# A change to a kernel

A Trainium2 kernel in Tile. Each change is traced through the code before it is run; then its result is given, and at the end why.

## The inputs

From the reference program:

~~~python
D_MODEL = 1024
BATCH = 1
SEQ = 256
DEPTH = 2
D_CONV_A = 512
CONV_A_WIDTH = 3
D_CONV_B = 512
CONV_B_WIDTH = 31
N_HEADS = 16
HEAD_DIM = 64
D_ATTN = N_HEADS * HEAD_DIM
BLOCK_Q = 128
N_GROUPS = 4
EXPERTS_PER_GROUP = 8
N_EXPERTS = N_GROUPS * EXPERTS_PER_GROUP
TOP_K = 2
D_EXPERT = 512
ROW_CHUNK = 256
LN_EPS = 1e-5
DEEPNORM_ALPHA = (2 * DEPTH) ** 0.25
DEEPNORM_BETA = (8 * DEPTH) ** -0.25
N_EVEN = (DEPTH + 1) // 2
N_ODD = DEPTH // 2
D_IN_EVEN = 3 * D_CONV_A + 2 * D_CONV_B
D_MIX_EVEN = D_CONV_A + D_CONV_B
N_HEADS_2 = D_MODEL // HEAD_DIM
MOBA_HEADS = N_HEADS_2 // 2
DIL_HEADS = N_HEADS_2 - MOBA_HEADS
MOBA_BLOCK = 256
MOBA_TOPK = 3
MOBA_QCHUNK = 16
DIL_PAIRS = ((128, 1), (512, 4), (2048, 16))
DIL_BLOCK = 128
NSA_HEADS = N_HEADS_2
NSA_GROUPS = 4
NSA_HPG = NSA_HEADS // NSA_GROUPS
NSA_CMP_LEN = 32
NSA_CMP_STRIDE = 16
NSA_CMP_HIDDEN = 2 * HEAD_DIM
NSA_SEL_BLOCK = 64
NSA_SEL_TOPN = 16
NSA_WINDOW = 512
NSA_WIN_BLOCK = 128
NSA_QCHUNK = 32
def setup_inputs(seed=0):
    out = dict(first_inputs(seed))
    for name, value in second_inputs(seed + 1).items():
        if name != "x":
            out[name + "_2"] = value
    return out
def setup_inputs(seed=0):
    import zlib
    import numpy as np
    out = dict(_drawn_inputs(seed))
    spreads = {}
    factors = {'even_conv_b_bias': 4.733,
     'even_norm_b_b': 8.0,
     'router_group_b': 8.0,
     'router_expert_b': 7.54,
     'norm_mix_2': 8.0,
     'norm_ffn_2': 5.122,
     'norm_ple_2': 200.0,
     'qn_moba_2': 8.0,
     'kn_moba_2': 8.0,
     'qn_dil_2': 8.0,
     'kn_dil_2': 8.0,
     'qn_nsa_2': 8.0,
     'kn_cmp_2': 88.179,
     'kn_slc_2': 8.0,
     'kn_win_2': 8.0,
     'cmp_k_pos_2': 8.0,
     'cmp_k_b1_2': 64.0,
     'cmp_k_b2_2': 170.788,
     'cmp_v_pos_2': 23.47,
     'cmp_v_b1_2': 200.0,
     'cmp_v_b2_2': 64.0}
    for name, (base, spread) in spreads.items():
        noise = np.random.default_rng([zlib.crc32(name.encode()), seed]).standard_normal(out[name].shape)
        drawn = base * np.exp(spread * noise) if base else spread * noise
        out[name] = jnp.asarray(drawn.astype(out[name].dtype))
    for name, factor in factors.items():
        out[name] = (out[name] * factor).astype(out[name].dtype)
    return out
~~~

## The kernel

This version passes the check below. Parts that the changes do not touch are left out, as marked.

~~~python
import heapq
from collections import deque
from contextlib import ExitStack
import numpy as np
import concourse.bass as bass
import concourse.tile as tile
from concourse import mybir
from concourse._compat import with_exitstack
F32 = mybir.dt.float32
F32R = mybir.dt.float32r
BF = mybir.dt.bfloat16
I32 = mybir.dt.int32
AF = mybir.ActivationFunctionType
OP = mybir.AluOpType
AX = mybir.AxisListType
PSUM = bass.MemoryType.PSUM
DRAM = bass.MemoryType.DRAM
SEQ = 256
D = 1024
# ... lines 20 to 23 left out
CAP = 32
NE = 32
NF = 11
LN_MIX_G, LN_MIX_B, LN_FFN_G, LN_FFN_B, NORM = 0, 2, 4, 6, 8
# ... lines 28 to 49 left out
def tile_kernel(ctx: ExitStack, tc: tile.TileContext, A, out, first=0, last=9):
    nc = tc.nc
    V, S, G, T, Q = nc.vector, nc.scalar, nc.gpsimd, nc.tensor, nc.sync
    NA, NB, NC, ND = 7, 6, 4, 3
    const = ctx.enter_context(tc.tile_pool(name="const", bufs=1))
    sm = ctx.enter_context(tc.tile_pool(name="sm", bufs=2))
    wa = ctx.enter_context(tc.tile_pool(name="wa", bufs=NA))
    hl = ctx.enter_context(tc.tile_pool(name="hl", bufs=4))
# ... lines 58 to 60 left out
    def bank():
        return psum.tile([128, 512], F32, name="ps", tag="ps")
    items, halves = [], []
    def dense(view, kind):
# ... lines 65 to 72 left out
        elif kind == "feat":
# ... lines 74 to 76 left out
        elif kind == "gate":
# ... lines 78 to 90 left out
    stage_half = {}
    moe_items = {}
    for s in range(first, last + 1):
        stage_half[s] = len(halves)
# ... lines 95 to 102 left out
        elif s in (1, 3):
            moe_items[s] = len(items)
            for e in range(NE):
# ... lines 106 to 109 left out
        elif s == 2:
# ... lines 111 to 115 left out
        elif s == 4:
# ... lines 117 to 120 left out
        elif s in (5, 8):
# ... lines 122 to 127 left out
        elif s in (6, 9):
# ... lines 129 to 131 left out
        else:
            w = A["w_in_nsa_2"][0]
            for j, n in enumerate(("k", "v")):
# ... lines 135 to 143 left out
    block2 = min([i for i, h, c in halves[stage_half[4]:]], default=0) if 4 in stage_half else \
# ... lines 145 to 151 left out
    def usable(p, i):
# ... lines 153 to 156 left out
        return p == "b" or any(s in with_c and m <= i < m + 6 * NE for s, m in moe_items.items())
# ... lines 158 to 183 left out
    for i, sh, cut in halves:
        half_uses[i] = half_uses.get(i, 0) + 1
    here = [0]
    on_pool = [False]
    begun = set()
    def split_high(n):
        while high_at[0] < min(n, len(halves)):
            j = high_at[0]
            i, (k, m), cut = halves[j]
            src = cut(take(i))
            h = hl.tile([128, 1024], F32R, name="wh", tag="h")
            l = hl.tile([128, 1024], F32R, name="wl", tag="l")
            hv, lv = [t[:, :k * m].rearrange("p (k n) -> p k n", k=k) for t in (h, l)]
            S.activation(hv, src, AF.Copy)
            split_tiles[j] = (hv, lv, src)
            high_at[0] += 1
    def split_to(n):
        split_high(n)
        while split_at[0] < min(n, len(halves)):
            j = split_at[0]
            i = halves[j][0]
            hv, lv, src = split_tiles[j]
            eng = G if on_pool[0] else V
            eng.tensor_tensor(out=lv, in0=src, in1=hv.bitcast(F32), op=OP.subtract)
            split_tiles[j] = (hv, lv)
            half_uses[i] -= 1
            if not half_uses[i]:
                done(i)
            split_at[0] += 1
    def limit(n):
        for s in (1, 3):
            if s in moe_items and s not in begun:
                n = min(n, stage_half[s])
        return n
    def half(look=0):
        j = here[0]
        split_to(limit(j + 1 + look))
# ... lines 221 to 230 left out
    def tick():
# ... lines 232 to 234 left out
        split_to(limit(here[0] + 3))
# ... lines 236 to 239 left out
    x = const.tile([128, 2, D], F32, name="x")
# ... lines 241 to 256 left out
    ident = const.tile([128, 128], F32, name="ident")
    G.affine_select(ident, ones_t, [[-1, 128]], OP.is_equal, 0.0, base=0, channel_multiplier=1)
# ... lines 259 to 261 left out
    def vector_loads(vr):
        lo, hi = (0 if first < 4 else 8), (14 if last > 3 else 8)
        for j, n in enumerate(("ln_mix_g", "ln_mix_b", "ln_ffn_g", "ln_ffn_b", "norm_mix_2", "norm_ffn_2",
# ... lines 265 to 269 left out
        def go():
            ps = bank()
            for k in range(8):
                T.transpose(ps[:, k * 14:k * 14 + hi], vr[0:hi, k * 128:(k + 1) * 128], ident[:hi, :hi])
# ... lines 274 to 287 left out
    if last > 3:
# ... lines 289 to 291 left out
    def block2_consts(ta, tb):
# ... lines 293 to 296 left out
        for j, n in enumerate(("qn_moba_2", "qn_dil_2", "qn_nsa_2", "kn_moba_2", "kn_dil_2", "kn_cmp_2",
# ... lines 298 to 303 left out
        def go():
            ps = bank()
            T.transpose(ps[:, 0:8], qrows.rearrange("p a b -> p (a b)"), ident[:8, :8])
# ... lines 307 to 322 left out
    def warm(n):
        ps = bank()
        for _ in range(n if first < 4 else 0):
            T.matmul(ps, onesb, onesb[:, None, :].to_broadcast([128, 4, 128]), start=True, stop=True)
    def mm3(ps, lh, ll, rh, rl, start, stop, **kw):
        T.matmul(ps, lh, rh, start=start, stop=False, **kw)
        T.matmul(ps, lh, rl, start=False, stop=False, **kw)
        T.matmul(ps, ll, rh, start=False, stop=stop, **kw)
    def feat_unit(xh, xl, opening=False):
        ps = bank()
# ... lines 333 to 346 left out
        ps = bank()[:, 0:256]
# ... lines 348 to 351 left out
    def tok_unit(xh, xl):
        ps = bank()
        for kh in range(2):
            h, l = half()
            for c in range(2):
                s = slice(c * 128, (c + 1) * 128)
                for kk in range(4):
                    k = kh * 4 + kk
                    mm3(ps[:, c * 256:(c + 1) * 256], xh[:, k, s], xl[:, k, s], h[:, kk, :], l[:, kk, :],
                        k == 0 and c == 0, k == 7, skip_group_check=True)
# ... lines 362 to 365 left out
    def rstd(src, eps, scale, name):
        n = src.shape[1]
        t = sm.tile([128, n], F32, name=name + "e")
        V.tensor_scalar(t, src, scale, eps, op0=OP.mult, op1=OP.add)
        r = sm.tile([128, n], F32, name=name + "r")
# ... lines 371 to 382 left out
    class Rows:
        def __init__(self, c):
            self.c = c
            self.st = sm.tile([128, 2, 6], F32, name="lnst")
            self.src = [x[:, c, n * 512:(n + 1) * 512] for n in range(2)]
        def add(self, n, ps):
            v = self.src[n]
            V.scalar_tensor_tensor(v, v, ALPHA, ps, op0=OP.mult, op1=OP.add)
            V.bn_stats(self.st[:, n, :], v)
        def take(self, n, ps):
            self.src[n] = ps
            V.bn_stats(self.st[:, n, :], ps)
        def begin(self):
# ... lines 396 to 411 stand in the diff
        for i in range(4):
            k = 4 * kq + i
            T.transpose(ps[:, i * 128:(i + 1) * 128], v[:, k * 128:(k + 1) * 128], ident)
        return ps.rearrange("p (k t) -> p k t", k=4)
    def mixer_out(yh, yl, layer):
        acc = [[bank() for _ in range(2)] for _ in range(2)]
        for u in range(4):
            h, l = half()
            for c in range(2):
                s = slice(c * 128, (c + 1) * 128)
                for k in range(4):
                    mm3(acc[c][u // 2][:, (u % 2) * 256:(u % 2) * 256 + 256], yh[:, k, s], yl[:, k, s], h[:, k, :],
                        l[:, k, :], k == 0 and u % 2 == 0, False, skip_group_check=True)
            tick()
        drain()
        split_to(limit(here[0] + 4))
        hs = [half() for _ in range(4)]
        rows_ = [Rows(c) for c in range(2)]
        for c in range(2):
            s = slice(c * 128, (c + 1) * 128)
            for q, n in ((0, 0), (0, 1), (1, 0), (1, 1)) if not c else ((0, 0), (1, 0), (0, 1), (1, 1)):
                h, l = hs[2 * q + n]
                for i in range(2):
                    k = 4 + 2 * q + i
                    mm3(acc[c][n], yh[:, k, s], yl[:, k, s], h[:, i, :], l[:, i, :], False, k == 7,
                        skip_group_check=True)
                if q:
                    rows_[c].add(n, acc[c][n])
            rows_[c].begin()
            rows_[c].end(x[:, c, :])
        give_c(2 * layer + 1)
    def conv_mix():
        with tc.tile_pool(name="cm", bufs=1, reuse_waits="tile") as cp:
# ... lines 445 to 470 left out
            V.tensor_reduce(out=i4, in_=ident.rearrange("p (s f) -> p f s", s=4), axis=AX.X, op=OP.add)
            wv = cp.tile([128, 4, 4, 8], F32, name="wv")
            G.memset(wv, 0.0)
            for c in range(2):
                for kq in range(2):
                    v = turned(c, kq)
                    s = (slice(None), slice(4 * kq, 4 * kq + 4), slice(c * 128, (c + 1) * 128))
                    S.activation(xh[s], v, AF.Copy)
                    V.tensor_tensor(out=xl[s], in0=v, in1=xh[s].bitcast(F32), op=OP.subtract)
                split_to(c + 1)
            def vecs():
                ps = bank()
                for b in range(4):
                    T.transpose(ps[:, b * 37:(b + 1) * 37], fvr[:, b * 128:(b + 1) * 128], ident[:37, :37])
                V.tensor_copy(vec.rearrange("p a b -> p (a b)"), ps[:, :148])
            def tap_rows():
                for s in range(4):
                    n = 8 - s // 3
                    for c in range(4):
                        o, v = wv[32 * s:32 * s + 32, :, c, 0:n], vec[32 * c:32 * c + 32, :, 3 + s:4 + s + 4 * (n - 1):4]
                        if c % 2:
                            S.activation(o, v, AF.Copy)
                        else:
                            V.tensor_copy(o, v)
            def tap_diag(i):
                V.tensor_tensor(out=wd[i], in0=i4[:, None, :].to_broadcast([128, 64, 32]),
                                in1=wv[:, 2 * i:2 * i + 2].rearrange("p b c q -> p (b c q)")[:, :, None]
                                .to_broadcast([128, 64, 32]), op=OP.mult)
            def shifted():
                for b in range(2):
                    ps = [bank()[:, 0:28 + SEQ] for _ in range(4)]
                    for s in range(4):
                        for c in range(4):
                            f = slice(32 * c, 32 * c + 32)
                            T.matmul(ps[c][32 * s:32 * s + 32], ident[f, f], gp[f, b, s:s + 28 + SEQ], start=True,
                                     stop=True)
                    for c in range(4):
                        if c % 2:
                            S.activation(gs[:, b, c, :], ps[c], AF.Copy)
                        else:
                            V.tensor_copy(gs[:, b, c, :], ps[c])
            def conv(i):
# ... lines 513 to 518 left out
                for b in range(2):
                    S.activation(yb[:, 2 * i + b, :], ps[:, b * SEQ:(b + 1) * SEQ], AF.Identity,
                                 bias=vec[:, 2 * i + b, 34:35])
# ... lines 522 to 540 left out
            def b_sum():
# ... lines 542 to 544 left out
                for b in range(4):
                    V.tensor_tensor(out=yb[:, b, :], in0=yb[:, b, :], in1=m[:, :256], op=OP.subtract)
                    S.activation(sq[:, b, :], yb[:, b, :], AF.Square)
            def b_stats():
                p2 = bank()
                for b in range(4):
                    for c in range(2):
                        T.matmul(p2[:, c:c + 1], sq[:, b, c * 128:(c + 1) * 128], o512[:, 0:1],
                                 start=b == 0 and c == 0, stop=b == 3, skip_group_check=True)
                kept["r"] = rstd(p2[:, 0:2], LN_EPS, 1.0, "bn")
            def b_scale():
                sd = bank()
                rc = cp.tile([128, 2, 128], F32, name="rc", tag="sg")
                V.tensor_copy(rc, kept["r"][:, :, None].to_broadcast([128, 2, 128]))
                for c in range(2):
                    T.transpose(sd[:, c * 128:(c + 1) * 128], rc[:, c, :], ident)
                for b in range(4):
                    V.tensor_tensor(out=yb[:, b, :], in0=yb[:, b, :], in1=sd[:, 0:256], op=OP.mult)
                    S.activation(yb[:, b, :], yb[:, b, :], AF.Silu, scale=vec[:, b, 35:36], bias=vec[:, b, 36:37])
            def b_split(yh, yl):
                for b in range(0, 4, 2):
                    S.activation(yh[:, 4 + b:6 + b, :], yb[:, b:b + 2, :], AF.Copy)
                    V.tensor_tensor(out=yl[:, 4 + b:6 + b, :], in0=yb[:, b:b + 2, :],
                                    in1=yh[:, 4 + b:6 + b, :].bitcast(F32), op=OP.subtract)
            for i in range(2):
                pc = feat_unit(xh, xl)
                sc = cp.tile([128, 2, SEQ], F32, name="sc", tag="sg")
                S.activation(sc, pc.rearrange("p (a b) -> p a b", a=2), AF.Copy)
# ... lines 573 to 575 left out
                for b in range(2):
                    S.activation(ya[:, b, :], ap[:, b, 0:SEQ], AF.Copy, scale=vec[:, 2 * i + b, 0:1])
# ... lines 578 to 581 left out
                if not i:
                    conv(1)
                    yh, yl = take_c(2)
                    for n, f in enumerate((b_sum, b_stats, b_scale, lambda: b_split(yh, yl))):
                        later(n + 1, f)
                pb = feat_unit(xh, xl)
                s = slice(2 * i, 2 * i + 2)
                V.tensor_tensor(out=ya, in0=ya, in1=pb.rearrange("p (a b) -> p a b", a=2), op=OP.mult)
                S.activation(yh[:, s, :], ya, AF.Copy)
                V.tensor_tensor(out=yl[:, s, :], in0=ya, in1=yh[:, s, :].bitcast(F32), op=OP.subtract)
            give_c(1)
            mixer_out(yh, yl, 0)
    rt = {}
    def router_loads(layer):
        mp = rt["pool"]
# ... lines 597 to 602 left out
        def go():
# ... lines 604 to 609 left out
            V.tensor_tensor(out=rw, in0=rw, in1=fvec[:, :, g:g + 1].to_broadcast([128, 8, 36]), op=OP.mult)
            rt.update(rw=rw, lgc=lgc)
        return go
    def router(mp):
        rw = rt["rw"]
        xt = [hl.tile([128, 4, SEQ], F32, name="xt", tag="l") for _ in range(2)]
# ... lines 616 to 618 left out
        def logits(c):
            s = slice(c * 128, (c + 1) * 128)
            for kq in range(2):
                S.activation(xt[kq][:, :, s], turned(c, kq), AF.Copy)
            warm(2)
            T.matmul(lg[c], ones_t[0:1, :], rt["lgc"], start=True, stop=False)
# ... lines 625 to 632 left out
        dt = hl.tile([128, D], F32, name="dt", tag="l")
        dsp = dt[:, 0:512].rearrange("p (c e s) -> p c e s", c=2, e=8)
# ... lines 635 to 637 left out
        def choose(c, between=None):
            b = slice(c, c + 1)
# ... lines 640 to 642 left out
            V.tensor_tensor_reduce(out=em[:, c].rearrange("p (g e) -> p g e", g=4),
                                   in0=lg[c][:, 4:36].rearrange("p (g e) -> p g e", g=4),
                                   in1=pen[:, c, :, None].to_broadcast([128, 4, 8]), scale=1.0, scalar=-3e38,
                                   op0=OP.add, op1=OP.max, accum_out=m1[:, b])
            if between:
                between()
            largest(eq1[:, c], mx1[:, b], em[:, c], m1[:, b], 32)
            V.tensor_scalar(eq2[:, c], eq1[:, c], mx1[:, b], -3.0 * BIG, op0=OP.is_equal, op1=OP.mult)
            V.tensor_tensor_reduce(out=em[:, c], in0=em[:, c], in1=eq2[:, c], scale=1.0, scalar=-3e38, op0=OP.add,
# ... lines 652 to 655 left out
        def place(c):
            q = slice(c * 32, (c + 1) * 32)
# ... lines 658 to 661 left out
            V.tensor_tensor(out=dsp[:, c, 0:4], in0=pos[:, c, 0:4, None].to_broadcast([128, 4, CAP]),
                            in1=iot[:, None, :].to_broadcast([128, 4, CAP]), op=OP.is_equal)
        def first():
            place(0)
            warm(8)
            gather_mm(pg, 0, dsp[:, 0, 0:4])
# ... lines 668 to 672 left out
        warm(2)
        place(1)
        warm(2)
        gather_mm(pg, 1, dsp[:, 1, 0:4])
        rt.update(pos=pos, first=pg, dt=dt)
        def weights():
# ... lines 679 to 685 left out
            for c in range(2):
                V.tensor_scalar(ge[:, c], lg[c][:, 0:4], gm[:, c:c + 1], None, op0=OP.subtract)
            S.activation(ge, ge, AF.Exp)
            V.tensor_reduce(out=gg, in_=ge, axis=AX.X, op=OP.add)
            V.tensor_tensor(out=m2, in0=m2, in1=m1, op=OP.subtract)
# ... lines 691 to 694 left out
            V.tensor_tensor(out=oh1, in0=oh1, in1=den[:, :, None].to_broadcast([128, 2, 32]), op=OP.mult)
            V.tensor_tensor(out=oh2, in0=oh2, in1=m2[:, :, None].to_broadcast([128, 2, 32]), op=OP.mult)
            V.tensor_tensor(out=oh1, in0=oh1, in1=oh2, op=OP.add)
            rt.update(wt=oh1, flag=flag)
        rt["weights"] = weights
    def gather_mm(ps, c, dsp):
        for k in range(8):
            T.matmul(ps[k // 4][:, k % 4 * 128:k % 4 * 128 + 128], x[:, c, k * 128:(k + 1) * 128],
                     dsp.rearrange("p e s -> p (e s)"), start=k % 4 == 0 and c == 0, stop=c == 1,
                     skip_group_check=True)
    def moe(layer):
        stage = 2 * layer + 1
        with tc.tile_pool(name="wd", bufs=ND, reuse_waits="tile") as wd, \
                tc.tile_pool(name="mg", bufs=2, reuse_waits="tile") as mg:
            pools["d"] = wd
            begun.add(stage)
# ... lines 711 to 713 left out
            base = moe_items[stage]
            acc = [bank() for _ in range(4)]
            gain, bias = fv(LN_MIX_G + layer), fv(LN_MIX_B + layer)
            xgs, y4s, hts = {}, {}, {}
            dsp = rt["dt"][:, 0:512].rearrange("p (c e s) -> p c e s", c=2, e=8)
            dwt = rt["dt"][:, 512:].rearrange("p (q t) -> p q t", q=2)
            def put(o, ps, k):
                if k < 4:
                    S.activation(o, ps, AF.Identity, scale=gain(k), bias=bias(k))
                else:
                    V.tensor_scalar(o, ps, gain(k), bias(k), op0=OP.mult, op1=OP.add)
            def gathered(g, hb, ps):
                if not hb:
                    xgs[g] = [hl.tile([128, 4, 8 * CAP], F32, name="xg", tag="h") for _ in range(2)]
# ... lines 728 to 731 left out
            def dispatch(g):
                e = 0 if g else 4
                n = 8 - e
                V.tensor_tensor(out=dsp[:, :, e:], in0=rt["pos"][:, :, 8 * g + e:8 * g + 8, None]
                                .to_broadcast([128, 2, n, CAP]),
                                in1=iot[:, None, None, :].to_broadcast([128, 2, n, CAP]), op=OP.is_equal)
            def gather(g, hb):
                ps = [bank(), bank()]
                for c in range(2):
                    gather_mm(ps, c, dsp[:, c, 4 * hb:4 * hb + 4])
                gathered(g, hb, ps)
            def weigh(g):
                V.tensor_tensor(out=dsp, in0=dsp,
                                in1=rt["wt"][:, :, 8 * g:8 * g + 8, None].to_broadcast([128, 2, 8, CAP]), op=OP.mult)
                ps = bank()
                for q in range(2):
                    for c in range(2):
# ... lines 749 to 758 stand in the diff
                        k = 2 * kq + kk
                        r = xgs[g][k // 4][:, k % 4, el * CAP:(el + 1) * CAP]
                        for j in range(4):
                            T.matmul(pu[32 * j:32 * j + 32, 0:256], r, w[:, kk, :, j, :], start=k == 0, stop=k == 7)
                    done(i)
                hs = mg.tile([128, 128], F32, name="hs")
                S.activation(hs, pu[:, 0:128], AF.Silu)
                V.tensor_tensor(out=hs, in0=hs, in1=pu[:, 128:256], op=OP.mult)
                hts[e] = hs
            def turn(e):
                ph = bank()
                T.transpose(ph[:, 0:128], hts[e], ident)
                ht = mg.tile([128, 128], F32, name="ht")
                V.tensor_copy(ht, ph[:, 0:128])
                hts[e] = ht
            def down(e):
                pd = bank()
                for jq in range(2):
                    i = base + 6 * e + 4 + jq
                    w = take(i).rearrange("p (k n) -> p k n", k=2)
                    for jj in range(2):
                        j = 2 * jq + jj
                        for c in range(4):
                            T.matmul(pd[32 * c:32 * c + 32, 0:256], hts[e][:, 32 * j:32 * j + 32],
# ... lines 783 to 798 stand in the diff
                for c in range(2):
                    for n in range(2):
                        T.matmul(acc[2 * c + n], al, x[:, c, n * 512:(n + 1) * 512], start=False, stop=False)
            def norm_rows(name):
                t = hl.tile([128, D], F32, name="lnr", tag="l")
                for j in range(2):
                    Q.dma_start(t[j:j + 1, :], A[name + ("_g", "_b")[j]][layer:layer + 1, :])
                return t
            def row_norm(t, n):
                q = slice(n * 512, (n + 1) * 512)
                for j, op in ((0, OP.mult), (1, OP.add)):
                    ps = bank()
                    T.matmul(ps, ident[0:2, j:j + 1].to_broadcast([2, 128]), t[0:2, q], start=True, stop=True)
                    for c in range(2):
                        V.tensor_tensor(out=x[:, c, q], in0=x[:, c, q], in1=ps, op=op)
            def overflow():
                pos, wt = rt["pos"], rt["wt"]
                rv = nc.values_load(rt["flag"], min_val=0, max_val=SEQ)
                with tc.If(rv > CAP):
                    V.tensor_scalar(pos, pos, float(CAP), 1.0 / ALPHA, op0=OP.is_gt, op1=OP.mult)
                    V.tensor_tensor(out=pos, in0=wt, in1=pos, op=OP.mult)
                    wo = dram.tile([2, 128, NE], F32, name="wo")
                    G.dma_start(wo.rearrange("c p e -> p c e"), pos)
                    wcol = sm.tile([128, 2, 1], F32, name="wcol")
                    xt = [hl.tile([128, 4, SEQ], F32, name="xt", tag="h") for _ in range(2)]
                    wf = hl.tile([128, 8, 128], F32, name="wf", tag="l")
                    wh = hl.tile([128, D], F32, name="wh", tag="l")
                    wdt, hh = wh[:, 0:512], wh[:, 512:768]
                    pu, py = bank(), bank()
                    for c in range(2):
                        for k in range(8):
                            T.transpose(py[:, 0:128], x[:, c, k * 128:(k + 1) * 128], ident)
                            V.tensor_copy(xt[k // 4][:, k % 4, c * 128:(c + 1) * 128], py[:, 0:128])
                    with tc.For_i(0, NE, 1) as ei:
# ... lines 833 to 837 left out
                                G.dma_start(wf, wuv[:, :, a * 512 + j * 128:a * 512 + (j + 1) * 128])
                                for k in range(8):
                                    T.matmul(pu[:, a * 256:(a + 1) * 256], wf[:, k, :], xt[k // 4][:, k % 4, :],
                                             start=k == 0, stop=k == 7)
                            S.activation(hh, pu[:, 0:256], AF.Silu)
                            V.tensor_tensor(out=hh, in0=hh, in1=pu[:, 256:512], op=OP.mult)
                            for n in range(2):
                                G.dma_start(wdt, wdv[:, j, n * 512:(n + 1) * 512])
                                for c in range(2):
                                    T.matmul(py, hh[:, c * 128:(c + 1) * 128], wdt, start=True, stop=True)
                                    o = x[:, c, n * 512:(n + 1) * 512]
                                    V.scalar_tensor_tensor(o, py, wcol[:, c, :], o, op0=OP.mult, op1=OP.add)
            gathered(0, 0, rt["first"])
            early = None
# ... lines 852 to 862 stand in the diff
                    gather(0, 1)
                    weigh(0)
                if e == 4 and early:
                    early()
                g, el = divmod(e, 8)
                if g < 3:
                    if el == 4:
                        dispatch(g + 1)
                    elif el in (5, 6):
                        gather(g + 1, el - 5)
                if e % 4 == 1 and e > 4:
                    combine(e // 4 - 1)
                if el == 2 and g:
                    weigh(g)
                if el == 7:
                    del xgs[g]
                if e == 18:
                    lnr = norm_rows("ln_mix")
                if e in (23, 24):
                    row_norm(lnr, e - 23)
                if e == 27:
# ... lines 884 to 889 stand in the diff
            down(NE - 1)
            warm(6)
# ... lines 892 to 917 stand in the diff
            else:
                lnr = norm_rows("ln_ffn")
                for n in range(2):
                    row_norm(lnr, n)
    def stick_mix():
        with tc.tile_pool(name="st", bufs=1, reuse_waits="tile") as cp, \
                tc.tile_pool(name="stw", bufs=2, reuse_waits="tile") as cw:
            xh, xl, yh, yl = take_c()
            identb = cp.tile([128, 128], BF, name="identb")
            G.affine_select(identb, ones_t, [[-1, 128]], OP.is_equal, 0.0, base=0, channel_multiplier=1)
            neg = cw.tile([128, 128], F32, name="neg", tag="kt", bufs=1)
            G.memset(neg, -BIG)
            negb = cp.tile([128, 128], BF, name="negb")
# ... lines 931 to 934 left out
            nones = none.to_broadcast([128, 128])
# ... lines 936 to 938 left out
            warm(6)
            for c in range(2):
                vs = [turned(c, kq) for kq in range(2)]
                warm(5 if c == 0 else 8)
                xf = [cw.tile([128, 4, 128], F32, name="xf", tag=t, bufs=3 if c else 1)
                      for t in (("sp", "sp") if c else ("vt", "kt"))]
                for i in range(4):
                    S.activation(xf[0][:, i, :], vs[0][:, i, :], AF.Identity, scale=g(i), bias=b(i))
                    V.tensor_scalar(xf[1][:, i, :], vs[1][:, i, :], g(4 + i), b(4 + i), op0=OP.mult, op1=OP.add)
                for kq in range(2):
                    s = (slice(None), slice(4 * kq, 4 * kq + 4), slice(c * 128, (c + 1) * 128))
                    S.activation(xh[s], xf[kq], AF.Copy)
                    (V if c else G).tensor_tensor(out=xl[s], in0=xf[kq], in1=xh[s].bitcast(F32), op=OP.subtract)
            split_to(here[0] + 3)
# ... lines 953 to 956 left out
            def end_norm(n, op):
                v = x[:, :, n * 512:(n + 1) * 512]
                V.tensor_tensor(out=v, in0=v, in1=gb[-1][:, None, :].to_broadcast([128, 2, 512]), op=op)
            end_load("ln_ffn_g", 0)
            for i, (n, name, op) in enumerate(((0, "ln_ffn_g", OP.mult), (0, "ln_ffn_b", OP.add),
# ... lines 962 to 965 left out
            later(5, rt["prep"])
            def zmm(o, l, r, start=False, stop=False):
                T.matmul(o, l, r, start=start, stop=stop, skip_group_check=True)
            def attn(hg, qt, kt, vt):
                st = {}
                def scores(m):
                    zs = [bank()[:, 0:384] for _ in range(2)]
                    for lo in (0, 128):
                        for r in range(2):
                            q = slice(64 * r, 64 * r + 64)
                            zmm(zs[r][:, 256:384] if lo else zs[r][:, 0:256], kt[q, m, lo:lo + 128], qt[q, m, lo:],
                                start=not lo)
                    for z in zs:
                        zmm(z.rearrange("p (a t) -> p a t", a=3)[:, 0:3:2], identb,
                            negb[:, None, :].to_broadcast([128, 2, 128]))
# ... lines 981 to 983 left out
                    S.activation(sp, sp, AF.Exp, scale=-1.0)
                    S.activation(sp, sp, AF.Ln, bias=ones_t[:, 0:1])
# ... lines 986 to 988 left out
                def parts(m):
                    zs, sp = st[m]
                    sh = cw.tile([128, 2, 384], F32R, name="sh")
                    S.activation(sh, sp, AF.Copy)
                    sl = cw.tile([128, 2, 384], F32R, name="sl", tag="sp", bufs=3)
                    V.tensor_tensor(out=sl, in0=sp, in1=sh.bitcast(F32), op=OP.subtract)
# ... lines 995 to 1005 left out
                def values(m):
                    a = st[m]
                    po = bank()
                    for i in range(2):
                        for r in range(2):
                            f = slice(m * 128 + r * 64, m * 128 + r * 64 + 64)
# ... lines 1012 to 1018 left out
                    S.activation(yh[:, k, :], po[:, 0:256], AF.Copy)
                    V.tensor_tensor(out=yl[:, k, :], in0=po[:, 0:256], in1=yh[:, k, :].bitcast(F32), op=OP.subtract)
# ... lines 1021 to 1023 left out
            for hg in range(4):
                ps = feat_unit(xh, xl, not hg)
                qt = cp.tile([128, 2, SEQ], F32, name="qt")
                S.activation(qt[:, 0, :], ps[:, 0:256], AF.Copy, scale=0.125)
# ... lines 1028 to 1038 left out
    class Norm:
# ... lines 1040 to 1045 left out
        def put(self, u, alone=False):
            if u < 4:
                for k in (2 * u, 2 * u + 1):
                    if alone and u % 2:
                        V.tensor_scalar(self.h[:, k, :], xt2[:, k, :], self.g(k), None, op0=OP.mult)
                    else:
                        S.activation(self.h[:, k, :], xt2[:, k, :], AF.Copy, scale=self.g(k))
            if u:
                for k in (2 * u - 2, 2 * u - 1):
                    V.scalar_tensor_tensor(self.l[:, k, :], xt2[:, k, :], self.g(k), self.h[:, k, :].bitcast(F32),
                                           op0=OP.mult, op1=OP.subtract)
            if u == 4:
                split_to(limit(here[0] + 3))
            for v in self.squares.get(u, ()):
# ... lines 1060 to 1063 left out
                elif v == 3:
# ... lines 1065 to 1068 left out
        def stats(self):
# ... lines 1070 to 1074 left out
            self.r = rstd(ps[:, 0:2], RMS_EPS, 1.0 / D, "rms")
            self.rq = sm.tile([128, 2], F32, name="rq")
            V.scalar_tensor_tensor(self.rq, self.r, 1.0 / 64, self.r, op0=OP.mult, op1=OP.mult)
        def spread(self):
            self.rb = self.pool.tile([128, SEQ], F32, name="rb")
            ps = bank()
            for c in range(2):
                rc = self.pool.tile([128, 128], F32, name="rc", bufs=2)
                V.tensor_copy(rc, self.r[:, c:c + 1].to_broadcast([128, 128]))
                T.transpose(ps[:, c * 128:(c + 1) * 128], rc, ident)
            S.activation(self.rb, ps[:, 0:256], AF.Copy)
    def enter(norm):
        g, b = fv(LN_FFN_G + 1), fv(LN_FFN_B + 1)
        rows_ = rt.get("rows")
        if rows_ is None:
            rows_ = [hl.tile([128, D], F32, name="xn", tag="l") for _ in range(2)]
            for c in range(2):
                V.tensor_copy(rows_[c], x[:, c, :])
        warm(8)
        for c in range(2):
            vs = [turned(c, kq, rows_) for kq in range(2)]
            warm(8)
            for j in range(8):
# ... lines 1098 to 1101 left out
                elif k < 4:
                    S.activation(o, v, AF.Identity, scale=g(k), bias=b(k))
# ... lines 1104 to 1107 left out
    def leave(u, pool):
        ps = bank()
        for c in range(2):
            for m in range(2):
                T.transpose(ps[:, c * 256 + m * 128:c * 256 + m * 128 + 128],
                            xt2[:, 2 * u + m, c * 128:(c + 1) * 128], ident)
        o = pool.tile([128, 2, 256], F32, name="ot", bufs=2)
        v = ps.rearrange("p (c d) -> p c d", c=2)
        S.activation(o[:, 0, :], v[:, 0, :], AF.Copy)
# ... lines 1117 to 1120 left out
        V.tensor_tensor(out=xt2[:, 2 * u:2 * u + 2, :], in0=xt2[:, 2 * u:2 * u + 2, :],
                        in1=ps.rearrange("p (m t) -> p m t", m=2), op=OP.add)
        nxt(u)
    def feat_out(yh, yl, nxt):
        pss = [bank() for _ in range(4)]
        def part(u, h, l, c0, ks):
            for m in range(2):
                q = slice(c0 + m * 128, c0 + m * 128 + 128)
                for i, k in enumerate(ks):
                    mm3(pss[u][:, m * 256:(m + 1) * 256], h[:, i, q], l[:, i, q], yh[:, k, :], yl[:, k, :],
                        k == 0 and m == 0, k == 7, skip_group_check=True)
                if not m:
                    middle()
        for k in range(0, 8, 2):
            if k == 6:
                drain()
            for j in range(2):
                h, l = half()
                for u in (2 * j, 2 * j + 1):
                    part(u, h, l, (u % 2) * 256, (k, k + 1))
                    if k == 6:
                        add_unit(u, pss[u], nxt)
                        if u == 2:
                            split_high(limit(here[0] + 2))
# ... lines 1145 to 1147 left out
    def head_norm(pool, ps, norm, name):
# ... lines 1149 to 1151 left out
        ss = sm.tile([128, 2, 4], F32, name="hss")
        V.tensor_reduce(out=ss, in_=sq.rearrange("p (c h d) -> p c h d", c=2, h=4), axis=AX.X, op=OP.add)
        V.tensor_tensor(out=ss, in0=ss, in1=norm.rq[:, :, None].to_broadcast([128, 2, 4]), op=OP.mult)
        V.tensor_scalar(ss, ss, RMS_EPS, None, op0=OP.add)
        rr = sm.tile([128, 2, 4], F32, name="hrs")
        G.tensor_tensor(out=rr, in0=ss, in1=expo[:, 0:8].rearrange("p (c h) -> p c h", c=2), op=OP.pow)
        o = pool.tile([128, 2, 256], F32, name=name, tag="tk", bufs=2)
        def scale():
            V.tensor_tensor(out=rr, in0=rr, in1=norm.r[:, :, None].to_broadcast([128, 2, 4]), op=OP.mult)
            for c in range(2):
                V.tensor_tensor(out=o[:, c, :].rearrange("p (h d) -> p h d", h=4), in0=v[:, c],
                                in1=rr[:, c, :, None].to_broadcast([128, 4, 64]), op=OP.mult)
        return o, scale
    def turn_heads(o, perm, swap):
        ps = bank()
# ... lines 1167 to 1171 left out
    def put_q(qt, ps, gcol):
        S.activation(qt[:, 0, :], ps[:, 0], AF.Copy, scale=qgain[:, gcol:gcol + 1])
        V.tensor_scalar(qt[:, 1, :], ps[:, 1], qgain[:, gcol:gcol + 1], None, op0=OP.mult)
    def two_heads(qt, kt, n):
        bk = [bank(), bank()]
        for a, lo in ((0, 0), (n, 128)):
            for r in range(2):
                q = slice(64 * r, 64 * r + 64)
# ... lines 1180 to 1182 left out
    def scaled_values(pool, ps, r, name, **kw):
        o = pool.tile([128, 2, 256], F32, name=name, **kw)
        for c in range(2):
            S.activation(o[:, c, :], ps[:, c * 256:(c + 1) * 256], AF.Copy, scale=r[:, c:c + 1])
        return o
    def bias_load(dst, which, h0, n):
        for hf in range(2):
            S.dma_start(dst[:, :, hf * 128:(hf + 1) * 128],
                        flat(lines, (which * 16 + h0) * 512 + (1 - hf) * 128, [[1, 128], [512, n], [1, 128]]))
    PARTS = ((256, 128), (0, 256))
    class Pair:
# ... lines 1194 to 1196 left out
        def a(self):
            banks = self.scores()
            m = sm.tile([128, 2, 2], F32, name="sM", bufs=3)
            l = self.l = sm.tile([128, 2, 2], F32, name="sL", bufs=3)
            s = self.s = self.pool.tile([128, 2, 384], F32, name="sS", bufs=3)
            for r in range(2):
                for c, (a, n) in enumerate(PARTS):
                    V.tensor_tensor_reduce(out=s[:, r, a:a + n], in0=banks[r][:, self.starts[c]:self.starts[c] + n],
                                           in1=self.biases[r][:, 0:n], scale=1.0, scalar=3e38, op0=OP.add,
                                           op1=OP.min, accum_out=m[:, r, c:c + 1])
            for r in range(2):
                for c, (a, n) in enumerate(PARTS):
                    S.activation(s[:, r, a:a + n], s[:, r, a:a + n], AF.Exp, scale=-1.0, bias=m[:, r, c:c + 1],
                                 accum_out=l[:, r, c:c + 1])
        def b(self):
# ... lines 1212 to 1215 left out
            for r in range(2):
                for c, (a, n) in enumerate(PARTS):
                    V.tensor_scalar(s[:, r, a:a + n], s[:, r, a:a + n], l[:, r, c:c + 1], None, op0=OP.mult)
        def c(self):
            o = self.p = self.pool.tile([128, 2, 384], F32, name="pT", bufs=2)
            for r in range(2):
                pt = bank()
                for i, a in enumerate((256, 128, 0)):
                    T.transpose(pt[:, i * 128:(i + 1) * 128], self.s[:, r, a:a + 128], jdent)
                S.activation(o[:, r, :], pt[:, 0:384], AF.Copy)
        def d(self):
            self.values(self.p)
    def pv(po, vt, fs, p, start, stop, **kw):
        for i in range(2):
            for r in range(2):
                q = slice(64 * r, 64 * r + 64)
# ... lines 1232 to 1235 left out
    def heads_out(yh, yl, k, po):
        S.activation(yh[:, k, :], po[:, 0:256], AF.Copy)
        V.tensor_tensor(out=yl[:, k, :], in0=po[:, 0:256], in1=yh[:, k, :].bitcast(F32), op=OP.subtract)
    def ab_mix(bp, cur, nxt, sl):
        with tc.tile_pool(name="ab", bufs=1, reuse_waits="tile") as cp, \
                tc.tile_pool(name="abw", bufs=2, reuse_waits="tile") as cw:
# ... lines 1242 to 1245 left out
            def attn(hg, kt, vt, bias):
                for m in range(2):
                    def scores(m=m):
                        return two_heads(qt[:, m, :], kt[:, m, :], 256)
                    def values(p, m=m):
                        po = bank()
                        pv(po, vt, [slice(m * 128 + r * 64, m * 128 + r * 64 + 64) for r in range(2)], p, True, True)
                        heads_out(yh, yl, 2 * hg + m, po)
                    t = Pair(cw, scores, (256, 0), [bias[:, 2 * m + r, :] for r in range(2)], None, values)
# ... lines 1255 to 1262 left out
            def bias_of(hg):
                bias = cw.tile([128, 4, 256], F32, name="bias")
                bias_load(bias, 0, 4 * hg, 4)
                return bias
            bias = bias_of(0)
            for hg in range(4):
# ... lines 1269 to 1277 left out
                def turn_k(kn=kn, kt=kt, dil=dil):
                    S.activation(kt, turn_heads(kn, ident, True), AF.Copy, scale=qgain[:, 3 + dil:4 + dil])
                later(2 + (hg < 3), turn_k)
                vt = scaled_values(cw, tok_unit(xh, xl), cur.r, "vt")
                attn(hg, kt, vt, bias)
                if hg < 3:
                    bias = bias_of(hg + 1)
# ... lines 1285 to 1287 left out
    def ffn(cp, cw, i, cur, nxt, extra):
        xh, xl = cur.h, cur.l
        acc = [bank() for _ in range(4)]
        act = {}
        def down(f, after=None):
            ah, al = act.pop(f)
            if after:
                hs = [half(), half(2)]
                for u in range(4):
                    for m in range(2 * u, 2 * u + 2):
                        q = slice(m * 128, (m + 1) * 128)
                        for k in range(2):
                            h, l = hs[k]
                            mm3(acc[u][:, (m % 2) * 256:(m % 2) * 256 + 256], h[:, 0, q], l[:, 0, q], ah[:, k, :],
                                al[:, k, :], False, k == 1, skip_group_check=True)
                    add_unit(u, acc[u], after)
                after(4)
                return
            for k in range(2):
                h, l = half()
                for m in range(8):
                    q = slice(m * 128, (m + 1) * 128)
                    mm3(acc[m // 2][:, (m % 2) * 256:(m % 2) * 256 + 256], h[:, 0, q], l[:, 0, q], ah[:, k, :],
                        al[:, k, :], f == 0 and k == 0 and m % 2 == 0, False, skip_group_check=True)
                tick()
# ... lines 1313 to 1391 left out
        on_pool[0] = False
        finish(7)
        nx(4)
    def nsa_mix(bp, sl, cur, nxt):
        with tc.tile_pool(name="ns", bufs=1, reuse_waits="tile") as cp, \
                tc.tile_pool(name="nsw", bufs=2, reuse_waits="tile") as cw:
# ... lines 1398 to 1468 left out
            def bias_of(g):
                bias = cw.tile([128, 4, 256], F32, name="bias")
# ... lines 1471 to 1638 left out
    def second_block():
        nonlocal jdent, sm
        with tc.tile_pool(name="b2", bufs=1, reuse_waits="tile") as bp, tc.tile_pool(name="sm2", bufs=2) as sm:
# ... lines 1642 to 1658 left out
            if first > 3:
                with tc.tile_pool(name="b2c", bufs=1) as cp:
# ... lines 1661 to 1670 left out
            for i, base in ((0, 5), (1, 8)):
                if base == 8 and s0 <= 7 <= last:
                    cur = nsa_mix(bp, sl, cur, nxt(7))
                if s0 <= base + 1 and last >= base:
                    with tc.tile_pool(name="ff", bufs=1, reuse_waits="tile") as cp, \
                            tc.tile_pool(name="ffw", bufs=2, reuse_waits="tile") as cw:
# ... lines 1677 to 1693 left out
    with ExitStack() as es:
        if first < 4:
            rt["pool"] = es.enter_context(tc.tile_pool(name="mp", bufs=1, reuse_waits="tile"))
# ... lines 1697 to 1737 left out
~~~

## The check

Each version is built for the chip and then run in the instruction-level simulator with its race detector on. The run must end, and the outputs must be finite and agree with the reference within bounds. A version can fail by a data race, a semaphore race, a deadlock, NaN or inf, wrong values, a read of memory that it has not written, or a refusal by the build. The simulator fills memory that was never written with NaN and refuses most reads of bytes that still belong to an earlier tile. Tile gives a tile its slot at its first write; tiles of one tag take their slots in the order in which the code first writes them, while other ready work may be reordered; a deadlock over slots is found when the kernel is built.

## Change 1, to the kernel above

~~~diff
--- before.py
+++ after.py
@@ -396,16 +396,17 @@
             self.mv = sm.tile([128, 2], F32, name="lnmv")
             V.bn_aggr(self.mv, self.st)
             self.r = rstd(self.mv[:, 1:2], LN_EPS, 1.0, "ln")
-        def end(self, dst, split=False):
+        def shift(self):
+            self.nb = sm.tile([128, 1], F32, name="lnnb")
+            V.scalar_tensor_tensor(self.nb, self.mv[:, 0:1], -1.0, self.r, op0=OP.mult, op1=OP.mult)
+        def end(self, dst, scalar=0):
             mu, r = self.mv[:, 0:1], self.r
-            if split:
-                nb = sm.tile([128, 1], F32, name="lnnb")
-                V.scalar_tensor_tensor(nb, mu, -1.0, r, op0=OP.mult, op1=OP.mult)
-            V.tensor_scalar(dst[:, 0:512], self.src[0], mu, r, op0=OP.subtract, op1=OP.mult)
-            if split:
-                S.activation(dst[:, 512:], self.src[1], AF.Identity, scale=r, bias=nb)
-            else:
-                V.tensor_scalar(dst[:, 512:], self.src[1], mu, r, op0=OP.subtract, op1=OP.mult)
+            for n in range(2):
+                o = dst[:, n * 512:(n + 1) * 512]
+                if n < 2 - scalar:
+                    V.tensor_scalar(o, self.src[n], mu, r, op0=OP.subtract, op1=OP.mult)
+                else:
+                    S.activation(o, self.src[n], AF.Identity, scale=r, bias=self.nb)
     def turned(c, kq, rows=None):
         v = x[:, c, :] if rows is None else rows[c]
         ps = bank()
@@ -749,10 +750,12 @@
                         T.transpose(ps[:, q * 256 + c * 128:q * 256 + (c + 1) * 128],
                                     dsp[:, c, 4 * q:4 * q + 4, :].rearrange("p e s -> p (e s)"), ident)
                 S.activation(dwt.rearrange("p a b -> p (a b)"), ps, AF.Copy)
-            def up(e):
+            def up(e, between=()):
                 g, el = divmod(e, 8)
                 pu = bank()
                 for kq in range(4):
+                    if kq and len(between) >= kq:
+                        between[kq - 1]()
                     i = base + 6 * e + kq
                     w = take(i).rearrange("p (k a j f) -> p k a j f", k=2, a=2, j=4)
                     for kk in range(2):
@@ -783,16 +786,42 @@
                                      w[:, jj, c * 256:(c + 1) * 256], start=j == 0, stop=j == 3)
                     done(i)
                 q, ee = divmod(e, 4)
+                if e == NE - 1:
+                    y = y4s["last"] = hl.tile([128, D], F32, name="y4", tag="l")[:, 0:256]
+                    S.activation(y[:, 0:128], pd[:, 0:128], AF.Copy)
+                    V.tensor_copy(y[:, 128:256], pd[:, 128:256])
+                    return
                 if ee == 0:
                     y4s[q] = hl.tile([128, D], F32, name="y4", tag="l")
                 for c in range(4):
                     S.activation(y4s[q][32 * ee:32 * ee + 32, c * 256:(c + 1) * 256], pd[32 * c:32 * c + 32, 0:256],
                                  AF.Copy)
             def combine(q, cs=(0, 1)):
+                r = slice(0, 96 if q == 7 else 128)
                 for c in cs:
                     for n in range(2):
-                        T.matmul(acc[2 * c + n], dwt[:, q % 2, c * 128:(c + 1) * 128],
-                                 y4s[q][:, n * 512:(n + 1) * 512], start=q == 0, stop=q == 7)
+                        T.matmul(acc[2 * c + n], dwt[r, q % 2, c * 128:(c + 1) * 128],
+                                 y4s[q][r, n * 512:(n + 1) * 512], start=q == 0, stop=q == 7)
+            def weigh_last():
+                dt = rt["dt"]
+                for c in range(2):
+                    V.tensor_copy(dt[:, c * 256:c * 256 + 128].rearrange("p (a s) -> p a s", a=4),
+                                  dsp[:, c, 7:8, :].to_broadcast([128, 4, CAP]))
+                ps = bank()
+                for c in range(2):
+                    T.transpose(ps[:, c * 128:(c + 1) * 128], dt[:, c * 256:c * 256 + 128], ident)
+                S.activation(dt[:, 0:256], ps[:, 0:256], AF.Copy)
+            def combine_last():
+                dt, y = rt["dt"], y4s["last"]
+                for i, cs in enumerate(((0, 1, 2, 3), (1, 0, 3, 2))):
+                    if i:
+                        warm(1)
+                    for c in cs:
+                        t = c % 2 ^ i
+                        r = slice(32 * c, 32 * c + 32)
+                        T.matmul(acc[2 * t + c // 2][:, c % 2 * 256:c % 2 * 256 + 256],
+                                 dt[r, t * 128:(t + 1) * 128], y[r, :], start=False, stop=True,
+                                 skip_group_check=True)
             def residual():
                 al = mg.tile([128, 128], F32, name="al", tag="hs")
                 V.tensor_scalar(al, ident, ALPHA, None, op0=OP.mult)
@@ -852,11 +881,14 @@
             if last > 3 and layer == 0:
                 early = block2_consts(*[hl.tile([128, D], F32, name="consts", tag="l") for _ in range(2)])
             for e in range(NE):
-                up(e)
+                if e < NE - 1:
+                    up(e)
+                else:
+                    up(e, [lambda: down(e - 1), lambda: None, lambda: combine(NE // 4 - 1)])
                 if e == 0:
                     dispatch(0)
                     rt["weights"]()
-                else:
+                elif e < NE - 1:
                     down(e - 1)
                 turn(e)
                 if e == 1:
@@ -884,6 +916,8 @@
                     overflow()
                 if e == 28:
                     residual()
+                if e == 27:
+                    weigh_last()
                 if e == 29 and layer == 0 and last > 1:
                     rt["prep"] = router_loads(1)
             warm(4)
@@ -892,26 +926,28 @@
             dst = [x[:, c, :] for c in range(2)] if last == stage or stage == 1 else \
                 [hl.tile([128, D], F32, name="xn", tag="h") for _ in range(2)]
             r = [Rows(c) for c in range(2)]
-            for c in range(2):
-                combine(NE // 4 - 1, (c,))
+            combine_last()
             del pools["d"]
             while "d" in free:
                 free.remove("d")
+            ahead = stage_half.get(stage + 1, 0) + stage // 3 + 1
             if last > stage:
-                on_pool[0] = True
-                split_to(stage_half[stage + 1] + 1)
+                split_high(ahead)
                 if layer == 0:
                     nc.scalar.preload_act_table_set("natural_log_exp_and_others")
             for n in range(2):
                 r[0].take(n, acc[n])
             r[0].begin()
             r[1].take(0, acc[2])
-            r[0].end(dst[0], True)
+            r[0].shift()
+            r[0].end(dst[0], 2)
             r[1].take(1, acc[3])
             r[1].begin()
-            r[1].end(dst[1], True)
-            if stage == 3 and last > stage:
-                split_to(stage_half[stage + 1] + 2)
+            r[1].shift()
+            r[1].end(dst[1], 1)
+            if last > stage:
+                on_pool[0] = True
+                split_to(ahead)
             rt["rows"] = dst
             if last > stage:
                 on_pool[0] = False
~~~

### Trace

1. Hunks in order.
- `Rows`: `shift()` writes `lnnb`; `end(dst, scalar)` puts 0, 1 or 2 halves on ScalarE.
- `up`: callbacks before kq=1,2,3.
- `down(31)`: new `hl` tag "l" tile; two engines copy `pd` into `y[:, 0:256]`.
- `combine`: for q=7, K is rows 0:96.
- `weigh_last`: rewrites `dt[:, 0:384]`, one bank.
- `combine_last`: eight K=32 matmuls into `acc`.
- Loop: `down(30)` and `combine(7)` inside `up(31)`; `weigh_last` at e=27.
- Tail: `split_high(ahead)` early, `split_to(ahead)` after the norms.

2. Data flow of experts 28 to 30. `down(28)` at e=29 has q=7, ee=0 and creates `y4s[7]`, rows 0:32. `down(29)` at e=30 writes rows 32:64. `down(30)` before kq=1 of `up(31)` writes rows 64:96. `combine(7)` before kq=3 reads `y4s[7][0:96]` and `dwt[0:96, 1]`. All those rows are written; rows 96:128 are never read. `hts[30]` comes from `turn(30)` at e=30. `dwt` is `dt[:, 512:]`, last written by `weigh(3)` at e=26; q%2=1 holds experts 28 to 31, with 32 rows each. `weigh_last` stays below column 384, so `dwt` survives. `combine(6)` runs at e=29, before.

3. `weigh_last` aliasing. `dsp[:, c, e, s]` is column c*256+e*32+s. Expert 7 of group 3 sits at 224:256 (c=0) and 480:512 (c=1). Copies write 0:128 and 256:384, disjoint from both sources. `dsp` was multiplied by the weights at e=26; the last `gather` (g=3) ran at e=22, so after `weigh(3)` only the copies of `weigh_last` still read `dsp`. The transposes give `ps[(a s), c*128+token]`, and the ScalarE copy writes `dt[:, 0:256]` after both, since it reads `ps`. Result: row block a, columns t*128:(t+1)*128 hold expert 31's weights for token chunk t, four replicas.

4. `combine_last` values. `pd[32c:32c+32, 0:256]` is output columns c*256 onward, so `y[32c:32c+32, :]` is the same. With `t = (c % 2) ^ i`:
- i=0: c=0 → acc[0][0:256]; c=1 → acc[2][256:512]; c=2 → acc[1][0:256]; c=3 → acc[3][256:512].
- i=1: c=1 → acc[0][256:512]; c=0 → acc[2][0:256]; c=3 → acc[1][256:512]; c=2 → acc[3][0:256].
`acc[2t+n]` is token chunk t, feature half n=c//2, quarter c%2: all eight pieces are hit once and correctly. `start=False` accumulates on bits set by `combine(0)` over the full banks; no other first matmul touches those live banks. `stop=True` was already given in `combine(7)`; the Trainium skill, "PSUM — Partial Sum Buffer", states that the last-matmul flag has no observable effect, and `skip_group_check=True` is passed.

5. Do row tiles meet in a bank? Each matmul has K=32 starting at partition 32c, so it is row tile c, and writes all 128 partitions. Bank acc[0] is written by row tile 0 (i=0) and row tile 1 (i=1); acc[2] by 1 then 0; acc[1] by 2 then 3; acc[3] by 3 then 2. The same PSUM page warns that different row tiles must not access one bank at the same time and that software has to synchronise them; disjoint columns do not help. Tile gives two TensorE instructions only queue order, which does not cover writes from different row tiles. Within one round the four banks differ, so each round alone is clean.

6. What separates the rounds? Only `warm(1)`: one matmul with `onesb` over the full array into its own `bank()`, issued when `first < 4`, which holds whenever `moe` runs. It carries no data dependency on `acc`, and no semaphore wait lies between round 0 and round 1. The Trainium skill, "TensorE: Matmul & The Clock Gate", states that matmuls start and end in program order. A full-array matmul occupies every row group, so if it stays in place the two rounds plausibly do not overlap in the array. Two weaknesses remain: nothing in the printed lines pins the `warm` matmul between the rounds, as Tile may reorder ready work, and the page does not state that a later matmul's writes begin only after an earlier one's drain. The placing of `warm(1)` and the swapped order (1, 0, 3, 2) show the separator is intended. This stays the open risk: a possible bank conflict, not a certain one.

7. Neighbours before round 0. `combine(7)` wrote the `acc` banks long before, with the kq=3 matmuls of `up(31)`, `turn(31)`, `warm(4)`, `down(31)` and `warm(6)` between, and round 0 waits on `y`, which follows `down(31)` completing. That wait orders it.

8. `down(31)` reads `pd` from ScalarE and VectorE, one bank. Tile serialises same-bank pairs of two engines within a tensor, so the copies run in turn. Both operands are fp32 with one PSUM input: legal. All 128 partitions of `pd[:, 0:256]` are written.

9. Slots of tag "l", bufs=4. At the end: `dt` (now live until `combine_last`, as before until the last combine), `y4s[7]` (released after `combine(7)`), `y4s["last"]`. `lnr` is done at e=24, `wf` and `wh` at e=27, `y4s[6]` at e=29. At most three live. After `combine_last` all are free. `split_high` allocates `h` and `l`, but `l` is first written in `split_to(ahead)` later.

10. Slots of tag "h". `ahead` is stage_half+1 for stage 1 and stage_half+2 for stage 3, the earlier totals. At stage 3, two `wh` tiles plus two `xn` tiles make 4; `xgs[3]` is released after `up(31)`. The `wh` tiles are now written before `xn`, all four fit, and the old code held the same four at its end. The second subtract at stage 3 runs on GpSimd as before, `on_pool` being set; operands are SBUF.

11. PSUM banks. During `up(31)`: four `acc`, `pu`, `pd` of `down(30)`: six. `weigh_last` at e=27 adds one short-lived bank; `warm(1)` one beside `acc`. The pool size is left out.

12. `Rows`. `lnnb` has bufs=2 and two tiles per stage; `shift` precedes each `end` with scalar>0. `r[0].end(dst[0], 2)` reads acc[0], acc[1] on ScalarE while VectorE reads acc[2], acc[3]: different banks. `mixer_out` calls `end` with scalar=0 and never touches `nb`. `take`/`done` order changes at expert 31 (down(30) items between up items); the loader lines are left out.

13. Weighing. Values, initialisation, slots and engine legality close. The riskiest new access is round 1 of `combine_last`, writing each `acc` bank from another row tile than round 0; the line that closes it is `warm(1)`, a full-array matmul between the rounds, together with the wait on `y` ahead of round 0. No fault is certain on every schedule. The forecast is a pass, with a PSUM bank conflict as the likeliest failure.

Verdict before the run: it passes the check (chance of passing: 62 in 100).

### Result

The version failed with a data race.

~~~text
PsumBankConflict: PSUM bank conflict (core 0): PE WRITE(ps_1509) and the earlier PE WRITE(ps_1509) both use PSUM bank 2, partitions 0-31, and nothing orders them: the earlier instruction is PE instruction #2724 and engine PE is only synchronized with PE instructions through #2711. PSUM collision: two Tensor Engine matmuls from different row tiles (stationary operands at SBUF partitions 0 and 32, tiling mode 32x128) write the same PSUM bank quadrant (partitions 0-127 and 0-127) without ordering. The PE array runs different row tiles of one tiling mode concurrently; on trn2 this is NRT error 1004 (PSUM_COLLISION) at 4 or more fp32 columns per matmul and silently wrong sums at 1-2 columns.
Prior Instruction I-4404 :  PE Matmult wait:S[DVE_49]>=304 out=[dt.float32@ps_1509_set:[[512, 128], [1, 256]]] in=[dt.float32@y4_4392_set:[[1024, 32], [1, 256]], dt.float32@dt_1394_set:[[1024, 32], [1, 128]]] start_tensor_calc=False stop_tensor_calc=True tile_size=(32, 128) tile_position=(0, 0) 
Current Instruction I-4410 :  PE Matmult out=[dt.float32@ps_1509_set+256:[[512, 128], [1, 256]]] in=[dt.float32@y4_4392_set+32768:[[1024, 32], [1, 256]], dt.float32@dt_1394_set+32768:[[1024, 32], [1, 128]]] start_tensor_calc=False stop_tensor_calc=True tile_size=(32, 128) tile_position=(32, 0)  update:S[PE_49]+=12
~~~

## Trying a fix

Steps 5 and 6 found it: I-4404, row tile 0, and I-4410, row tile 32, write ps_1509 in PSUM bank 2, and `warm(1)` does not order them. The repair gives each `acc` bank one 64-row tile, using zeroed weights to separate its two quarters.

~~~diff
--- before.py
+++ after.py
@@ -811,16 +811,17 @@
                 for c in range(2):
                     T.transpose(ps[:, c * 128:(c + 1) * 128], dt[:, c * 256:c * 256 + 128], ident)
-                S.activation(dt[:, 0:256], ps[:, 0:256], AF.Copy)
+                G.memset(dt[:, 0:512], 0.0)
+                for a in range(4):
+                    r = slice(32 * a, 32 * a + 32)
+                    S.activation(dt[r, a % 2 * 256:a % 2 * 256 + 256], ps[r, 0:256], AF.Copy)
             def combine_last():
                 dt, y = rt["dt"], y4s["last"]
-                for i, cs in enumerate(((0, 1, 2, 3), (1, 0, 3, 2))):
-                    if i:
-                        warm(1)
-                    for c in cs:
-                        t = c % 2 ^ i
-                        r = slice(32 * c, 32 * c + 32)
-                        T.matmul(acc[2 * t + c // 2][:, c % 2 * 256:c % 2 * 256 + 256],
-                                 dt[r, t * 128:(t + 1) * 128], y[r, :], start=False, stop=True,
-                                 skip_group_check=True)
+                for p in range(2):
+                    for t in range(2):
+                        for n in range(2):
+                            r = slice(64 * n, 64 * n + 64)
+                            T.matmul(acc[2 * t + n][:, p * 256:(p + 1) * 256],
+                                     dt[r, p * 256 + t * 128:p * 256 + (t + 1) * 128], y[r, :], start=False,
+                                     stop=True, skip_group_check=True)
             def residual():
                 al = mg.tile([128, 128], F32, name="al", tag="hs")
~~~

Bank `acc[2 * t + n]` now receives both last writes from row tile 64n, so queue order suffices. The zeroed half of `dt` removes the other quarter, and `y` is written on all 128 partitions. Columns 0:512 are cleared only after the transposes read them; `dwt` above them survives. No new tile or bank is needed. The remaining risk is a later fault, especially in stage 3, that the first one hid. Chance of passing: 84 in 100.

The patched version passed the check.

The run confirms that the conflict is gone and that no further fault shows in the check; the patched version was not run on a chip. It is a cure: both last writes to an `acc` bank now come from one 64-row tile. It gives up two of the four row tiles and the `warm(1)` between the rounds, and adds a GpSimd clear and three ScalarE copies to `weigh_last`. In `shifted`, each `ps[c]` already keeps one row tile.

## Why change 1 failed

The Trainium skill, "PSUM — Partial Sum Buffer", forbids different row tiles one bank at once and leaves the synchronising to software; Tile adds only queue order. Before the change, `combine` took all 128 rows for expert 31 too, so no row tiles met on `acc`.

That page measures error 1004 for writes of different row tiles of one tiling mode into one bank and quadrant; whether the `warm` matmul keeps them apart on a chip was not tried.

The trace in hindsight. Step 5 found the conflicting pair exactly. Step 6 weakened it: "if it stays in place the two rounds plausibly do not overlap in the array", after itself noting that "no semaphore wait lies between round 0 and round 1". Step 13 then named `warm(1)` as "the line that closes it" and said "No fault is certain on every schedule", as step 6 had ended on "a possible bank conflict, not a certain one". Both were false for the check: `warm` writes `ps = bank()` from `onesb` and touches neither `acc`, `dt` nor `y`, so it brings no wait on round 0. The wait on `y` cited there precedes round 0 only.

To carry over. When a change adds matmuls whose operands start at different 32-partition offsets, list for each PSUM bank the row tiles that write it. Where two row tiles of one tiling mode write the same bank and quadrant, they need a wait or an explicit drain between them, separate PSUM tiles or one row tile for both writes (in the patch a wider one); an unrelated matmul queued between them is not such a wait.
